# A change to a kernel

A Trainium2 kernel in Tile. Each change is traced through the code before it is run; then its result is given, and at the end why.

## The inputs

From the reference program:

~~~python
D_MODEL = 1024
BATCH = 1
SEQ = 512
DEPTH = 2
HEAD_DIM = 64
ROPE_DIMS = HEAD_DIM // 4
ROPE_THETA = 500000.0
Q_BLOCK = 128
CONV_W = 3
CONV_WIDTH = 512
DIFF_HEADS = 4
DIFF_V_DIM = 2 * HEAD_DIM
NSA_HEADS = 8
NSA_GROUPS = 2
NSA_HPG = NSA_HEADS // NSA_GROUPS
CMP_BLOCK = 32
CMP_STRIDE = 16
SEL_BLOCK = 64
SEL_TOPK = 16
N_LOCAL_SEL = 2
WINDOW = 512
PHI_HIDDEN = 128
BRANCH_WIDTH = 512
N_BRANCHES = 3
D_FF = 2816
ALPHA = (2 * DEPTH) ** 0.25
BETA = (8 * DEPTH) ** -0.25
LN_EPS = 1e-5
NEG = -1e30
BIG = 1e30
COL_SIZES = (CONV_WIDTH, CONV_WIDTH, CONV_WIDTH,
             DIFF_HEADS * 2 * HEAD_DIM, DIFF_HEADS * 2 * HEAD_DIM, DIFF_HEADS * DIFF_V_DIM,
             NSA_HEADS * HEAD_DIM, 6 * NSA_GROUPS * HEAD_DIM, N_BRANCHES * NSA_HEADS,
             N_BRANCHES * D_MODEL)
D_IN = sum(COL_SIZES)
SPLIT_POINTS = tuple(int(c) for c in np.cumsum(COL_SIZES)[:-1])
N_MIXERS = 2
N_A_LAYERS = (DEPTH + 1) // 2
N_B_LAYERS = DEPTH // 2
RMS_EPS = 1e-6
def setup_inputs(seed=0):
    out = dict(first_inputs(seed))
    for name, value in second_inputs(seed + 1).items():
        if name != "x":
            out[name + "_2"] = value
    return out
def setup_inputs(seed=0):
    import zlib
    import numpy as np
    out = dict(_drawn_inputs(seed))
    spreads = {}
    factors = {'diff_lambda': 2.957,
     'diff_subln': 6.569,
     'ffn_conv_b': 3.234,
     'a_gate_b_2': 8.0,
     'b_w1_2': 8.0,
     'b_w2_2': 8.0,
     'b_a0_2': 3.055,
     'b_a1_2': 3.023,
     'b_a2_2': 3.154,
     'b_gn_b_2': 8.0,
     'nsa_cmp_pos': 4.416,
     'a_conv_b_2': 3.256,
     'a_b_out_2': 3.48}
    for name, (base, spread) in spreads.items():
        noise = np.random.default_rng([zlib.crc32(name.encode()), seed]).standard_normal(out[name].shape)
        drawn = base * np.exp(spread * noise) if base else spread * noise
        out[name] = __import__('jax').numpy.asarray(drawn.astype(out[name].dtype))
    for name, factor in factors.items():
        out[name] = (out[name] * factor).astype(out[name].dtype)
    return out
~~~

## The kernel

This version passes the check below. Parts that the changes do not touch are left out, as marked.

~~~python
import math
from contextlib import ExitStack, contextmanager
import numpy as np
import concourse.bass as bass
import concourse.tile as tile
from concourse import mybir
F32 = mybir.dt.float32
F32R = mybir.dt.float32r
I32 = mybir.dt.int32
AF = mybir.ActivationFunctionType
OP = mybir.AluOpType
AX = mybir.AxisListType
S = 512
D = 1024
NT = 4
# ... lines 16 to 23 left out
        self.tiles, self.n = tiles, n
# ... lines 25 to 28 left out
LEADS = dict(ffn=(0, 22, 1), cross=(0, 1, 2), mlp=(0, 1, 2), lru=(8, 9))
# ... lines 30 to 57 left out
def const_cols():
# ... lines 59 to 73 left out
    for nm, a in (("cos", cs), ("sin", sn)):
        a = np.concatenate([a, a], 1).reshape(NT, 128, 16).transpose(1, 0, 2).reshape(128, 64)
        c.add(nm, a)
# ... lines 77 to 87 left out
def vec_cols(p):
# ... lines 89 to 99 left out
    for nm, src in (("lcb", "a_conv_b"), ("bin", "a_b_in"), ("gb", "a_gate_b"), ("lam", "a_lambda"), ("w0", "b_w0"),
                    ("a0", "b_a0"), ("kk", "b_k_k"), ("ka", "b_k_a"), ("rk", "b_r_k"), ("gng", "b_gn_g"), ("gnb", "b_gn_b")):
        c.add(nm, col(g(src).reshape(-1)))
# ... lines 103 to 105 left out
def layout(p):
    a = {"x": np.ascontiguousarray(p["x"][0])}
    cc, vc = const_cols(), vec_cols(p)
    a["cst"], a["vec"] = cc.array(), vc.array()
# ... lines 110 to 113 left out
        rows.append(np.concatenate([p["diff_lambda"][l].reshape(-1), np.tile(p["diff_subln"][l], 4),
                                    np.zeros(256, np.float32)]))
    for l in range(2):
        rows += [p["ln_gains_2"][l, j] for j in range(6)]
    rows += [p["a_b_out_2"][0], p["mem_norm_2"], p["b_gn_g_2"][0], p["b_gn_b_2"][0]]
    a["rows"] = np.ascontiguousarray(np.stack(rows))
    w2 = p["nsa_phi_w2"]
    a["phi2"] = np.ascontiguousarray(np.concatenate([w2, w2], 3))
    for l in range(2):
        w = p["w_in"][l]
        a[f"wq{l}"] = n_units(np.ascontiguousarray(w[:, 3072:3584][:, HP]))
        a[f"wkv{l}"] = n_units(w[:, 3584:4376], 396)
        a[f"wd{l}"] = n_units(w[:, 1536:3072])
        a[f"wa{l}"] = t_units(w[:, 0:1536])
        a[f"wg{l}"] = t_units(w[:, 4376:7448])
        a[f"wphi{l}"] = np.ascontiguousarray(
            p["nsa_phi_w1"][l].reshape(2, 2, 8, 128, 128).transpose(0, 1, 3, 2, 4)).reshape(4, 128, 1024)
        wb = p["w_branch"][l]
        wb = np.stack([wb[0], wb[1], wb[2][HP]])
        a[f"wb{l}"] = np.ascontiguousarray(
            wb.reshape(3, 4, 128, 4, 2, 128).transpose(0, 3, 2, 4, 1, 5)).reshape(12, 128, 1024)
        a[f"wo{l}"] = n_units(p["w_o"][l])
        a[f"wu{l}"] = t_units(p["ffn_w_up"][l])
        a[f"wn{l}"] = n_units(p["ffn_w_down"][l])
    g = lambda n: p[n + "_2"][0]
    a["mem"] = np.ascontiguousarray(p["mem_2"][0])
    a["cst2"] = rwkv_consts()
    a["wli"] = t_units(g("a_w_in"))
    a["wlg"] = np.ascontiguousarray(
        g("a_gate_w").reshape(8, 2, 128, 2, 128).transpose(0, 2, 3, 1, 4)).reshape(8, 128, 512)
    a["wlo"] = n_units(g("a_w_out"))
    wr = g("b_w_rkv")
    a["wrr"], a["wrk"], a["wrv"] = t_units(wr[0]), t_units(wr[1]), n_units(wr[2])
    cols = lambda w: w.reshape(8, 128, -1).transpose(1, 0, 2)
    a["wrwa"] = np.ascontiguousarray(np.concatenate([cols(g("b_w1")), cols(g("b_a1"))], 2)).reshape(1, 128, 1024)
    a["wrg1"] = np.ascontiguousarray(cols(g("b_g1"))).reshape(1, 128, 1024)
    tiles = lambda w: w.reshape(-1, 8, 128).transpose(1, 0, 2)
    a["wrl"] = np.ascontiguousarray(np.concatenate([tiles(g("b_w2")), tiles(g("b_a2"))], 1))
    a["wrg2"] = np.ascontiguousarray(tiles(g("b_g2")))
    a["wro"] = n_units(g("b_w_o"))
    for i in range(2):
        a[f"wcq{i}"] = t_units(p["c_w_q_2"][i])
        a[f"wck{i}"] = t_units(np.ascontiguousarray(p["c_w_kv_2"][i][:, :1024]))
        a[f"wcv{i}"] = n_units(np.ascontiguousarray(p["c_w_kv_2"][i][:, 1024:]))
        a[f"wco{i}"] = n_units(p["c_w_o_2"][i])
        a[f"wmu{i}"] = t_units(p["m_w_up_2"][i])
        a[f"wmd{i}"] = n_units(p["m_w_down_2"][i])
    return a, cc.off, vc.off
class Core:
    def __init__(self, ctx, tc, I, out, coff, voff):
        self.tc, self.nc, self.I, self.out = tc, tc.nc, I, out
        nc = tc.nc
        P = lambda n: ctx.enter_context(tc.tile_pool(name=n, bufs=1))
        self.gb = self.sb = P("gb")
        self.nb, self.rp, self.cfg, self.nph = None, None, {}, 0
        self.wp = P("wp")
        self.ps = ctx.enter_context(tc.tile_pool(name="ps", bufs=1, space=bass.MemoryType.PSUM))
        self.dr = ctx.enter_context(tc.tile_pool(name="dr", bufs=1, space=bass.MemoryType.DRAM))
        self.coff, self.voff, self.led, self.kvd = coff, voff, {}, {}
# ... lines 173 to 179 stand in the diff
        self.ident_r = self.sb.tile([128, 128], F32R, name="ident_r")
        self.mask_r = self.sb.tile([128, 128], F32R, name="mask_r")
        nc.scalar.activation(self.ident_r, self.ident, AF.Copy)
        nc.scalar.activation(self.mask_r, self.c("mask"), AF.Copy)
        self.hsel = self.c("hsel")
    def c(self, n):
        o, w = self.coff[n]
        return self.cst[:, o:o + w]
    def v(self, n, j=None):
        o, w = self.voff[n]
        return self.vec[:, o:o + w] if j is None else self.vec[:, o + j:o + j + 1]
    def t(self, shape, tag, bufs, dt=F32, name=None):
        return self.sb.tile(shape, dt, tag=tag, bufs=self.cfg.get(tag, bufs), name=name or tag)
    def g(self, shape, tag, bufs, dt=F32, name=None):
        return self.gb.tile(shape, dt, tag=tag, bufs=bufs, name=name or tag)
    @contextmanager
    def phase(self, which="sb", **cfg):
        old = getattr(self, which), self.cfg
        self.nph += 1
        with self.tc.tile_pool(name=f"{which}{self.nph}", bufs=1, reuse_waits="tile") as p:
            setattr(self, which, p)
            if which == "sb":
                self.cfg = cfg
            yield
            setattr(self, which, old[0])
            self.cfg = old[1]
    def late(self, ins):
        return self.tc.keep_in_program_order(ins)
    def in_turn(self, ins, prev):
        self.tc.add_manual_dep(ins.ins, prev.ins.name, NOSYNC, reason="order")
    def banks(self, n):
        return [self.bank("mm") for _ in range(min(n, 3))] + [self.bank("av") for _ in range(n - 3)]
    def bank(self, tag):
        return self.ps.tile([128, 512], F32, tag=tag, bufs={"mm": 3, "av": 1, "sc": 2, "tr": 2}[tag], name=tag)
    def row(self, i, w=1024, o=0, tag=None):
        if tag:
            t = self.t([128, w], tag, 1, name="row")
        elif self.nb is not None:
            t = self.nb.tile([128, w], F32, tag="row", bufs=3, name="row")
        else:
            t = self.t([128, w], "pp", 3, name="row")
        self.row_dma(t, i, w, o)
        return t
    def row_dma(self, t, i, w, o):
        src = self.I["rows"]
        self.late(self.nc.sync.dma_start(t, bass.AP(tensor=src.tensor, offset=src.offset + i * 1024 + o,
                                                    ap=[[0, 128], [1, w]])))
    def W(self, name, u):
        nc = self.nc
        w = self.I[name].shape[2]
        st = self.wp.tile([128, w], F32, tag="wst", bufs=2, name="wst")
        nc.sync.dma_start(st, self.I[name][u])
        hi = self.wp.tile([128, w], F32R, tag="whi", bufs=4, name="whi")
        lo = self.wp.tile([128, w], F32R, tag="wlo", bufs=3, name="wlo")
        nc.scalar.activation(hi, st, AF.Copy)
        nc.gpsimd.tensor_sub(lo, st, hi.bitcast(F32))
        return hi, lo
    def W_in(self, name, u, his, los):
        nc = self.nc
        st = self.wp.tile([128, 1024], F32, tag="wst", bufs=2, name="wst")
# ... lines 240 to 274 left out
    def lead(self, name, us, xT):
        w = [self.W(name, u) for u in us]
        pss = [self.bank("mm") for _ in us]
# ... lines 278 to 283 left out
        for u, ps in zip(us, pss):
# ... lines 285 to 289 left out
        ps = self.bank("mm")
# ... lines 291 to 295 left out
    def nmm(self, name, u0, xT, evac, cb=512, nk=8, tail=1, toks=NT, t0=0, tag="mm", side=()):
        pss = self.banks(toks) if tag == "mm" else [self.bank(tag) for _ in range(toks)]
# ... lines 298 to 323 left out
    def rsqrt(self, v, n, iters=3):
# ... lines 325 to 331 left out
        for _ in range(iters):
# ... lines 333 to 336 left out
    def rs1(self, v, n=1.0):
# ... lines 338 to 344 left out
        for _ in range(3):
# ... lines 346 to 360 left out
    def rows(self, name, n=1):
        return Rows([self.g([128, 1024], "x4", 4, name=name) for _ in range(4)], n)
    def newT(self):
        return self.big([128, KC, S], name="xTh"), self.big([128, KC, S], name="xTl")
    def pairs(self, T):
        return [(T[0][:, k, :], T[1][:, k, :]) for k in range(KC)]
    def pair(self, tag):
        return [self.t([128, S], tag, 8, F32R, n) for n in ("ph", "pl")]
    def ln_half(self, x, t, cb, st):
        if cb == 0:
            st[t] = self.g([128, 2, 6], "bst", 4)
        self.nc.vector.bn_stats(st[t][:, cb, :], x[:, t, cb * 512:cb * 512 + 512])
    def skew(self, gen=None):
        for _ in gen or ():
            pass
    def ln_fin(self, x, t, st, g, b, xT):
        nc = self.nc
        mv = self.g([128, 2], "bmv", 4)
        nc.vector.bn_aggr(mv, st[t])
        nm = self.g([128, 1], "rsq", 12)
        nc.vector.tensor_scalar(nm, mv[:, 0:1], -1.0, None, op0=OP.mult)
        ve = self.g([128, 1], "rsq", 12)
        nc.vector.tensor_scalar(ve, mv[:, 1:2], LN_EPS, None, op0=OP.add)
        hs = [x[:, t, i * 512:i * 512 + 512] for i in range(2)]
        for i in range(1 if t == NT - 1 else 2):
            nc.scalar.activation(hs[i], hs[i], AF.Identity, bias=nm)
            nc.gpsimd.tensor_mul(hs[i], hs[i], g[:, i * 512:i * 512 + 512])
        rs = self.rs1(ve)
        yield
        if t == NT - 1:
            nc.vector.scalar_tensor_tensor(hs[1], hs[1], nm, g[:, 512:1024], op0=OP.add, op1=OP.mult)
        for i in range(2):
            nc.vector.scalar_tensor_tensor(hs[i], hs[i], rs, b[:, i * 512:i * 512 + 512], op0=OP.mult, op1=OP.add)
        yield
        if xT is not None:
            self.to_T(x[:, t, :], xT, t)
    def rope(self, z, t, heads):
        nc = self.nc
        cs, sn = self.c("cos")[:, t * 16:t * 16 + 16], self.c("sin")[:, t * 16:t * 16 + 16]
        shp = list(heads.shape[:-1]) + [16]
        if len(shp) == 3:
            cb = cs.unsqueeze(1).to_broadcast(shp)
            sb = sn.unsqueeze(1).to_broadcast(shp)
        else:
            cb = cs.unsqueeze(1).unsqueeze(1).to_broadcast(shp)
            sb = sn.unsqueeze(1).unsqueeze(1).to_broadcast(shp)
        m1 = self.t(shp, "rope", 4)
        m2 = self.t(shp, "rope", 4)
        h = heads[..., 0:16]
        nc.vector.tensor_mul(m1, h, cb)
        nc.vector.tensor_mul(m2, h, sb)
        nc.vector.tensor_sub(heads[..., 0:8], m1[..., 0:8], m2[..., 8:16])
        nc.vector.tensor_add(heads[..., 8:16], m2[..., 0:8], m1[..., 8:16])
    def mixer(self, l, xT, x, xsrc):
        nc = self.nc
        merged = self.rows("merged", 2)
        zkv = self.big([128, NT, 792], F32, "zkv")
        zq = self.big([128, NT, 512], F32, "zq")
        for cb in range(2):
            def ev(t, ps, cb=cb):
                nc.scalar.activation(zkv[:, t, cb * 396:cb * 396 + 396], ps, AF.Copy)
            self.nmm(f"wkv{l}", cb * 4, xT, ev, cb=396)
        mT = self.mem_tiles(l)
# ... lines 424 to 437 stand in the diff
            o = (3 + 2 * kind) * 128
            nc.gpsimd.tensor_copy(V[kind], zkv[:, :, o:o + 128])
            ps = self.bank("tr")
            for t in range(NT):
                o = (2 + 2 * kind) * 128
                nc.tensor.transpose(ps[:, t * 128:t * 128 + 128], zkv[:, t, o:o + 128], self.ident)
            self.split(kTh[kind], kTl[kind], ps)
        kc_h = self.t([128, 2, 32], "kch", 1, F32R)
        kc_l = self.t([128, 2, 32], "kcl", 1, F32R)
        for g in range(2):
            r = slice((1 - g) * 64, (1 - g) * 64 + 64)
            for k_ in (kc_h, kc_l):
                nc.gpsimd.memset(k_[r, g, :].bitcast(F32), 0.0)
        vc = self.t([128, 128], "vc", 1)
        wphi = [[self.t([128, 512], "q", 8, name="wphi") for _ in range(4)] for _ in range(2)]
        for a in range(2):
            for c in range(4):
                self.late(nc.sync.dma_start(wphi[a][c], self.I[f"wphi{l}"][2 * a + c // 2][:, c % 2 * 512:c % 2 * 512 + 512]))
        for a in range(2):
            KK = self.t([128, 2, 528], "pp", 3, name="KK")
            nc.vector.memset(KK[:, :, 511:528], 0.0)
            ps = self.bank("tr")
            for t in range(NT):
                nc.tensor.transpose(ps[:, t * 128:t * 128 + 128], zkv[:, t, a * 128:a * 128 + 128], self.ident)
            for g in range(2):
                r = slice(64 * g, 64 * g + 64)
                nc.scalar.activation(KK[0:64, g, 0:512], ps[r], AF.Copy)
                nc.vector.tensor_copy(KK[64:128, g, 0:511], ps[r, 1:512])
            kp = self.t([128, 16, 2, 32], "pp", 3, name="kp")
            for g in range(2):
                nc.vector.tensor_tensor(
                    kp[:, :, g, :],
                    bass.AP(tensor=KK.tensor, offset=KK[:, g, :].offset,
                            ap=[KK.ap[0], [2, 16], [16, 32]]),
                    self.v(f"pos{l}{a}").unsqueeze(2).to_broadcast([128, 16, 32]), op=OP.add)
            hp = self.bank("av")
            for c in range(16):
                nc.tensor.matmul(hp[:, 0:64], wphi[a][c // 4][:, c % 4 * 128:c % 4 * 128 + 128],
                                 kp[:, c].rearrange("p g n -> p (g n)"), start=c == 0, stop=c == 15)
            w2 = self.t([128, 128], "phi2", 1)
            nc.gpsimd.dma_start(w2, self.I["phi2"][l, a])
            if a == 0:
                ht = self.t([128, 64], "ht", 1)
                nc.scalar.activation(ht, hp[:, 0:64], AF.Gelu)
                kps = self.bank("sc")
                nc.tensor.matmul(kps[:, 0:64], w2, ht, start=True, stop=True)
                for g in range(2):
                    r = slice(g * 64, g * 64 + 64)
                    self.split(kc_h[r, g], kc_l[r, g], kps[r, g * 32:g * 32 + 32])
            else:
                ht = self.t([128, 2, 4, 32], "pc", 1, name="ht2")
                for g in range(2):
                    nc.scalar.activation(
                        ht[:, g], hp[:, g * 32:g * 32 + 32].unsqueeze(1).to_broadcast([128, 4, 32]), AF.Gelu)
                vps = self.bank("sc")
                for g in range(2):
                    nc.tensor.matmul(vps[:, g * 64:g * 64 + 64], ht[:, g].rearrange("p a b -> p (a b)"),
                                     w2[:, 0:64], start=True, stop=True)
                nc.scalar.activation(vc, vps[:, 0:128], AF.Copy)
# ... lines 497 to 506 left out
        pct = [self.bank("tr") for _ in range(2)]
        for i in range(NT):
# ... lines 509 to 527 left out
            nc.vector.tensor_mul(ri, ri, gate[:, 0::3, i])
# ... lines 529 to 532 left out
        pcT = [self.t([128, S], "pt", 9, name="pcT") for _ in range(2)]
# ... lines 534 to 538 left out
        for j in range(4):
            av = self.bank("av")
            c32 = slice(j * 32, j * 32 + 32)
            for kind in range(2):
                PT = []
                for g in range(2):
# ... lines 545 to 549 left out
                    nc.vector.tensor_mul(rg, rg, gate[:, 3 * h + 1 + kind, :])
# ... lines 551 to 630 left out
        for h in range(4):
# ... lines 632 to 641 left out
            ss = self.g([128, NT], "sm4", 8)
            nc.scalar.activation(sq, av, AF.Square)
            nc.vector.tensor_reduce(ss, sq.rearrange("p (i d) -> p i d", i=4), axis=AX.X, op=OP.add)
            nc.vector.tensor_scalar(ss, ss, 1.0 / 128, LN_EPS, op0=OP.mult, op1=OP.add)
            rr = self.rsqrt(ss, NT)
# ... lines 647 to 742 left out
    def ffn(self, l, x, xT, pre=None):
# ... lines 744 to 746 left out
        def up(j):
# ... lines 748 to 759 left out
            nb = 9 if tag == "pt" else 8
            hh, hl = self.t([128, S], tag, nb, F32R, "hh"), self.t([128, S], tag, nb, F32R, "hl")
# ... lines 762 to 764 left out
        xT2 = self.newT()
        st = {}
        if pre is not None:
            work = self.workset()
        def down(gi):
            js = list(groups[gi])
            fin = gi == 2
            for cb in range(2):
                nu = len(js) // 2
                u0 = cb * 11 + js[0] // 2
                def evac(t, ps, cb=cb):
                    s = slice(cb * 512, cb * 512 + 512)
                    if gi == 0:
                        nc.vector.scalar_tensor_tensor(x[:, t, s], x[:, t, s], ALPHA, ps, op0=OP.mult, op1=OP.add)
                    else:
                        nc.vector.tensor_add(x[:, t, s], x[:, t, s], ps)
                    if fin:
                        self.ln_half(x, t, cb, st)
                        if cb == 1:
                            self.skew(fin_row(t))
                if fin and cb == 1:
                    self.tokens([hs[j] for j in js], kept, evac)
                    continue
                kept = []
                def keep(i):
                    kept.extend(self.W_in(f"wn{l}", 11 + js[0] // 2 + i, *self.halves(KEEP["ffn"][i])))
                self.nmm(f"wn{l}", u0, [hs[j] for j in js], evac, nk=len(js),
                         side=[lambda i=i: keep(i) for i in range(nu)] if fin else ())
            if fin:
                self.skew()
        def fin_row(t):
            yield from self.ln_fin(x, t, st, g, b, None if pre is not None else xT2)
            if pre is not None:
                yield from self.pre_norm(x, t, pre, work[t], xT2)
        self.lead(f"wu{l}", LEADS["ffn"], xT)
        for j in range(10):
            up(j)
        down(0)
        for j in range(10, 18):
            up(j)
        down(1)
        for j in range(18, 22):
            up(j)
        down(2)
        return x, self.pairs(xT2)
    def load_x(self):
        nc = self.nc
        x = self.rows("x")
        xT = self.newT()
        for t in range(NT):
            nc.sync.dma_start(x[:, t, :], self.I["x"][t * 128:t * 128 + 128, :])
            self.to_T(x[:, t, :], xT, t)
        return x, self.pairs(xT)
    def square(self, src, ss, i):
        j = self.nb.tile([128, 512], F32, tag="junk", bufs=1, name="junk")
        self.nc.scalar.activation(j[:, :src.shape[1]], src, AF.Square, accum_out=ss[:, i:i + 1])
    def rms(self, ss, n, eps):
        v = self.g([128, 1], "rsq", 12)
        self.nc.vector.tensor_scalar(v, ss[:, 0:1], ss[:, 1:2], n * eps, op0=OP.add, op1=OP.add)
# ... lines 824 to 830 stand in the diff
            e = nc.gpsimd if i == 0 else nc.vector
            e.tensor_mul(work[i], x[:, t, s], g[:, s])
        rs = self.rms(ss, D, RMS_EPS)
        yield
        dg = self.nb.tile([128, 128], F32, tag="dg", bufs=2, name="dg")
        nc.vector.tensor_scalar(dg, self.ident, rs, None, op0=OP.mult)
        ts = slice(t * 128, t * 128 + 128)
        for b in range(2):
            ps = self.bank("tr")
            for k in range(4):
                nc.tensor.matmul(ps[:, k * 128:k * 128 + 128], work[b][:, k * 128:k * 128 + 128], dg,
                                 start=True, stop=True)
            p3 = ps.rearrange("p (k t) -> p k t", k=4)
            if len(sink) == 2:
                self.split(sink[0][:, 4 * b:4 * b + 4, ts], sink[1][:, 4 * b:4 * b + 4, ts], p3)
            else:
                nc.scalar.activation(sink[0][:, 4 * b:4 * b + 4, ts], p3, AF.Copy)
    def post(self, x, t, work, ss):
        rs = self.rms(ss, D, RMS_EPS)
        yield
        for i in range(2):
            s = slice(i * 512, i * 512 + 512)
            self.nc.vector.scalar_tensor_tensor(x[:, t, s], work[i], rs, x[:, t, s], op0=OP.mult, op1=OP.add)
    def workset(self):
        return [[self.nb.tile([128, 512], F32, tag="work", bufs=8, name="work") for _ in range(2)] for _ in range(NT)]
    def out_proj(self, name, yT, x, post_g, pre_g, sink, bias=None, tiles=None):
        nc = self.nc
        work = self.workset()
# ... lines 859 to 865 stand in the diff
                self.square(ps, ss[t], cb)
                nc.vector.tensor_mul(work[t][cb], ps, gp[:, s])
            else:
                nc.vector.tensor_add(work[t][cb], ps, bo[:, s])
                self.square(work[t][cb], ss[t], cb)
                nc.gpsimd.tensor_mul(work[t][cb], work[t][cb], gp[:, s])
            if cb == 1:
                self.skew(fin_row(t))
        def fin_row(t):
            yield from self.post(x, t, work[t], ss[t])
            yield from self.pre_norm(x, t, gn, work[t], sink)
        if len(yT) == 2:
            for h in range(2):
                for cb in range(2):
                    self.nmm(name, 4 * cb, yT[h], lambda t, ps, cb=cb: ev(cb, t, ps), tail=1 if cb == 0 else 3,
                             toks=2, t0=2 * h)
                self.skew()
        else:
            self.two_pass(name, yT, ev, tiles)
        self.skew()
    def mem_tiles(self, i):
        nc = self.nc
        mT = [[self.t([128, 2, 256], "pt", 9, F32R, "memT") for _ in range(2)] for _ in range(4)]
        if i == 0:
            tmp = lambda n: self.t([128, 512], "tmp", 5, name=n)
            g = [tmp("row") for _ in range(2)]
            for b in range(2):
                self.row_dma(g[b], ROW_MEM, 512, b * 512)
            for t in range(2):
                ss = self.g([128, 2], "rsq", 12)
                w = []
                junk = self.t([128, 512], "pt", 9, name="junk")
                for b in range(2):
                    w.append(tmp("mem"))
                    nc.sync.dma_start(w[b], self.I["mem"][t * 128:t * 128 + 128, b * 512:b * 512 + 512])
                    nc.scalar.activation(junk, w[b], AF.Square, accum_out=ss[:, b:b + 1])
                rs = self.rms(ss, D, RMS_EPS)
                for b in range(2):
                    nc.vector.scalar_tensor_tensor(w[b], w[b], rs, g[b], op0=OP.mult, op1=OP.mult)
                    ps = self.bank("tr")
                    for k in range(4):
                        nc.tensor.transpose(ps[:, k * 128:k * 128 + 128], w[b][:, k * 128:k * 128 + 128], self.ident)
                    p3 = ps.rearrange("p (k t) -> p k t", k=4)
                    for k2 in range(2):
                        m = mT[2 * b + k2]
                        ts = slice(t * 128, t * 128 + 128)
                        self.split(m[0][:, :, ts], m[1][:, :, ts], p3[:, 2 * k2:2 * k2 + 2, :])
            self.memd = self.dr.tile([8, 128, 512], F32, name="memd")
        for a in range(8):
            v = mT[a // 2][a % 2].rearrange("p k t -> p (k t)").bitcast(F32)
            if i == 0:
                nc.sync.dma_start(self.memd[a], v)
            else:
                nc.sync.dma_start(v, self.memd[a])
        return [(mT[k // 2][0][:, k % 2], mT[k // 2][1][:, k % 2]) for k in range(8)]
    def mem_proj(self, i, mk):
        nc = self.nc
        tmp = lambda n: self.t([128, 512], "tmp", 5, name=n)
        kd = self.dr.tile([128, KC, 256], F32, name=f"kd{i}")
# ... lines 925 to 956 left out
        self.lead(f"wcq{i}", LEADS["cross"], xT)
        for m in range(8):
            ps = self.tmm(f"wcq{i}", m, xT)
            qs.append(self.pair("qqqqkkkk"[m]))
            self.split(qs[m][0], qs[m][1], ps, 1.0 / 16)
            if 2 <= m < 6:
                self.mem_split(kv, m - 2)
        o = []
        for h in range(4):
            P = self.t([128, NT, 256], "pp", 3, name="Pc")
            mx = self.g([128, NT], "sm4", 8)
            rs = self.g([128, NT], "sm4", 8)
            for t in range(NT):
                ts = slice(t * 128, t * 128 + 128)
                sc = self.bank("sc")
                for c in range(2):
                    m = 2 * h + c
                    self.mm3(sc[:, :256], qs[m][0][:, ts], qs[m][1][:, ts], kT[:, 0, m, :], kT[:, 1, m, :],
                             c == 0, c == 1)
                nc.vector.tensor_reduce(mx[:, t:t + 1], sc[:, :256], axis=AX.X, op=OP.max, negate=True)
                nc.scalar.activation(P[:, t, :], sc[:, :256], AF.Exp, bias=mx[:, t:t + 1], accum_out=rs[:, t:t + 1])
            ri = self.g([128, NT], "sm4", 8)
            nc.vector.reciprocal(ri, rs)
            for t in range(NT):
                nc.vector.tensor_scalar(P[:, t, :], P[:, t, :], ri[:, t:t + 1], None, op0=OP.mult)
            PT = []
            for kc in range(2):
                ps = self.bank("tr")
                for t in range(NT):
                    nc.tensor.transpose(ps[:, t * 128:t * 128 + 128], P[:, t, kc * 128:kc * 128 + 128], self.ident)
                PT.append(self.pair("pt"))
                self.split(PT[kc][0], PT[kc][1], ps)
            for c in range(2):
                m = 2 * h + c
                s = slice(m * 128, m * 128 + 128)
                ps = self.bank("mm")
                for kc in range(2):
                    self.mm3(ps, V[:, 0, kc, s], V[:, 1, kc, s], PT[kc][0], PT[kc][1], kc == 0, kc == 1)
                o.append(self.pair("qqqqkkkk"[m]))
                self.split(o[m][0], o[m][1], ps)
        T2 = self.newT()
        hold = []
        def tiles(i):
            if i % 2 == 0:
                hold.append(self.big([128, 2, 2, 1024], name="wres"))
            a = hold[-1][:, i % 2]
            return [a[:, 0]], [a[:, 1]]
        self.out_proj(f"wco{i}", o, x, post_g, pre_g, T2, tiles=[lambda i=i: tiles(i) for i in range(4)])
        return self.pairs(T2)
    def mlp(self, i, x, xT, post_g, pre_g, sink):
        nc = self.nc
        ends = [6, 12, 18, 22, 26, 32]
        groups = [range(a, b) for a, b in zip([0] + ends, ends)]
        hs = {}
        def up(j):
            ps = self.tmm(f"wmu{i}", j, xT)
            r = self.t([128, 512], "tmp", 5, name="relu")
            nc.scalar.activation(r, ps, AF.Relu)
            nc.vector.tensor_mul(r, r, ps)
# ... lines 1016 to 1022 stand in the diff
            sink.append(self.big([128, KC, S], F32, "hn"))
        def down(gi):
            js = list(groups[gi])
            fin = gi == len(groups) - 1
            nu = len(js) // 2
            for cb in range(2):
                def evac(t, ps, cb=cb):
                    if gi == 0:
                        nc.scalar.activation(work[t][cb], ps, AF.Copy)
                    else:
                        nc.vector.tensor_add(work[t][cb], work[t][cb], ps)
                    if fin:
                        self.square(work[t][cb], ss[t], cb)
                        nc.gpsimd.tensor_mul(work[t][cb], work[t][cb], gp[:, cb * 512:cb * 512 + 512])
                    if fin and cb == 1:
                        self.skew(fin_row(t))
                if fin and cb == 1:
                    self.tokens([hs[j] for j in js], kept, evac)
                    continue
                kept = []
                def keep(a):
                    kept.extend(self.W_in(f"wmd{i}", 16 + js[0] // 2 + a, *self.halves(KEEP["mlp"][a])))
                self.nmm(f"wmd{i}", cb * 16 + js[0] // 2, [hs[j] for j in js], evac, nk=len(js),
                         side=[lambda a=a: keep(a) for a in range(nu)] if fin else ())
            if fin:
                self.skew()
        def fin_row(t):
            yield from self.post(x, t, work[t], ss[t])
            if sink:
                yield from self.pre_norm(x, t, gn, work[t], sink)
            else:
                nc.sync.dma_start(self.out[t * 128:t * 128 + 128, :], x[:, t, :])
        self.lead(f"wmu{i}", LEADS["mlp"], xT)
        done = 0
        for gi, g in enumerate(groups):
            for j in range(done, min(g[-1] + 3, 32)):
                up(j)
            done = min(g[-1] + 3, 32)
            down(gi)
    def rglru(self, x, xT):
        nc = self.nc
        lam = self.v("lam")
        z = self.t([128, 8], "sm8", 8)
        s = self.t([128, 8], "sm8", 8)
        s2 = self.t([128, 8], "sm8", 8)
        p = self.t([128, 8], "sm8", 8)
        nc.vector.tensor_scalar(z, lam, -1.0, None, op0=OP.mult)
        nc.vector.tensor_max(s, z, lam)
        nc.scalar.activation(s, s, AF.Exp, scale=-1.0)
        nc.vector.tensor_scalar(p, s, 2.0, None, op0=OP.add)
        nc.vector.reciprocal(p, p)
        nc.vector.tensor_mul(s, s, p)
        nc.vector.tensor_mul(s2, s, s)
        nc.vector.tensor_scalar(p, s2, 1.0 / 17, 1.0 / 15, op0=OP.mult, op1=OP.add)
        nc.vector.tensor_mul(p, p, s2)
        for c in (13, 11, 9, 7, 5, 3):
            nc.vector.scalar_tensor_tensor(p, p, 1.0 / c, s2, op0=OP.add, op1=OP.mult)
        nc.vector.scalar_tensor_tensor(p, p, 1.0, s, op0=OP.add, op1=OP.mult)
        nc.vector.tensor_scalar(z, z, 0.0, None, op0=OP.max)
        sp = self.t([128, 8], "lru", 4)
        nc.vector.scalar_tensor_tensor(sp, p, 2.0, z, op0=OP.mult, op1=OP.add)
        m4 = self.t([128, 8], "lru", 4)
        p2 = self.t([128, 8], "lru", 4)
        nc.vector.tensor_scalar(m4, sp, -4.0, None, op0=OP.mult)
        nc.vector.tensor_scalar(p2, sp, 2.0, None, op0=OP.mult)
        hb = self.t([128, 16], "lru", 4)
        nc.vector.tensor_scalar(hb, self.v("gb"), 0.5, None, op0=OP.mult)
        yT = self.newT()
        self.lead("wli", LEADS["lru"], xT)
        tmp = lambda nm: self.t([128, 512], "tmp", 5, name=nm)
# ... lines 1093 to 1103 left out
                    nc.vector.scalar_tensor_tensor(cv[:, d:], u[:, :512 - d], self.v(f"lc{3 - d}", m), cv[:, d:],
                                                   op0=OP.mult, op1=OP.add)
                conv.append(cv)
                cs.append(self.pair("k"))
                self.split(cs[c][0], cs[c][1], cv)
            st[h] = conv, cs
        conv_in(0)
        last = None
        for h in range(4):
            if h < 3:
                conv_in(h + 1)
            conv, cs = st[h]
            gts = {}
            act = []
            for g in range(2):
                hi, lo = self.W("wlg", 4 * g + h)
                for c in range(2):
                    m = 2 * h + c
                    ps = self.bank("sc")
                    for k in range(2):
                        sl = slice((2 * c + k) * 128, (2 * c + k) * 128 + 128)
                        self.mm3(ps, hi[:, sl], lo[:, sl], cs[k][0], cs[k][1], k == 0, k == 1)
                    gt = self.t([128, 512], "pt", 9, name="gt")
                    act.append(nc.scalar.activation(gt, ps, AF.Tanh, scale=0.5, bias=hb[:, 8 * g + m:8 * g + m + 1]))
                    gts[g, c] = gt
            if last is not None:
                for a in act:
                    self.in_turn(a, last)
            aa, sqs = [], []
            for c in range(2):
                m = 2 * h + c
                a = self.t([128, 512], "q", 8, name="a")
                sq = tmp("sq")
                act.append(nc.scalar.activation(a, gts[0, c], AF.Exp, scale=m4[:, m:m + 1], bias=m4[:, m:m + 1]))
                act.append(nc.scalar.activation(sq, gts[0, c], AF.Tanh, scale=p2[:, m:m + 1], bias=p2[:, m:m + 1]))
                aa.append(a)
                sqs.append(sq)
            for c in range(2):
                last = nc.scalar.activation(sqs[c], sqs[c], AF.Sqrt)
                for a in act:
                    self.in_turn(last, a)
                act = [last]
            for c in range(2):
                m = 2 * h + c
                a, sq = aa[c], sqs[c]
                nc.vector.scalar_tensor_tensor(sq, a, 1.0, sq, op0=OP.add, op1=OP.mult)
                nc.vector.scalar_tensor_tensor(gts[1, c], gts[1, c], 1.0, conv[c], op0=OP.add, op1=OP.mult)
                nc.gpsimd.tensor_mul(sq, sq, gts[1, c])
                hh = self.t([128, 512], "q", 8, name="h")
                nc.vector.tensor_tensor_scan(hh, a, sq, 0.0, op0=OP.mult, op1=OP.add)
                ps = self.tmm("wli", m, xT)
                y = tmp("y")
                ins = nc.scalar.activation(y, ps, AF.Gelu_apprx_tanh, bias=self.v("bin", m))
                self.in_turn(ins, last)
                last = ins
                nc.vector.tensor_mul(hh, hh, y)
                self.split(yT[0][:, m, :], yT[1][:, m, :], hh, 0.5)
        T2 = self.newT()
        self.out_proj("wlo", self.pairs(yT), x, ROW_G + 1, ROW_G + 2, T2, bias=ROW_BOUT,
                      tiles=[lambda g=g: self.halves(g) for g in (["k"] * 4, ["k"] * 4, ["pt"] * 4, ["q"] * 4)])
# ... lines 1164 to 1170 stand in the diff
        K["off"] = cst[:, 384:416]
# ... lines 1172 to 1180 stand in the diff
        ma, dd = four("MA"), four("D")
        K["M"], K["A"] = ([ma[:, (2 * j + i) * 256:(2 * j + i + 1) * 256] for i in range(2)] for j in range(2))
        K["D"] = [dd[:, i * 512:i * 512 + 512].rearrange("p (u s) -> p u s", u=16) for i in range(2)]
        nc.gpsimd.memset(dd, 0.0)
        K["wa"], K["g"] = ([a[:, 0:512], a[:, 512:1024]] for a in (four("wa", F32R), four("hg", F32R)))
        K["tmp"] = self.t([128, 64], "itmp", 1)
        iv = K["iv"] = self.t([128, 256], "iv", 1)
        b = [self.big([128, KC, S], F32R, f"mx{i}") for i in range(3)]
        b3 = hn.rearrange("p k s -> p (k s)")
        q = lambda a, i, n: a[:, i * 512:(i + n) * 512]
        E = [self.t([128, 2048], "wse", 2) for _ in range(2)]
        K["SB"] = [[self.t([128, 64], "SB", 16) for _ in range(2)] for _ in range(8)]
        def mix(j, k):
            m = self.t([128, 512], "ea", 4, name="mix")
            nc.scalar.activation(m, hn[:, k, :], AF.Copy, scale=om[:, 8 * j + k:8 * j + k + 1])
            nc.vector.scalar_tensor_tensor(m[:, 1:], hn[:, k, :S - 1], self.v(f"mu{j}", k), m[:, 1:],
                                           op0=OP.mult, op1=OP.add)
            return m
        def mixT(j, out, ks, a, o):
            for i, k in enumerate(ks):
                m = mix(j, k)
                out.append((a[:, o + 2 * i, :], a[:, o + 2 * i + 1, :]))
                self.split(*out[-1], m)
        def raw(name):
            w = self.wp.tile([128, 1024], F32, tag="wst", bufs=2, name="wraw")
            nc.sync.dma_start(w, self.I[name][0])
            return w
        K["kr"] = [[self.rp.tile([128, 2, 256], F32, tag="rk", bufs=16, name="kr") for _ in range(8)]
                   for _ in range(2)]
        def evac(m, i, ps):
            for h in range(2):
                nc.scalar.activation(K["kr"][h][m][:, i, :], ps[:, h * 256:h * 256 + 256], AF.Copy)
        mk, mr, mv = [], [], []
        mixT(2, mk, range(4), b[0], 0)
        mixT(2, mk, range(4, 8), b[1], 0)
        ss = self.bank("sc")
        self.lead_k("wrk", range(3), mk)
        w = raw("wrwa")
        hid = self.bank("av")
        for m in range(8):
            ps = self.tmm("wrk", m, mk)
            evac(m, 0, ps)
            sq = self.t([128, 512], "ksq", 2)
            nc.scalar.activation(sq, ps, AF.Square, scale=self.v("kk", m))
            for h in range(2):
                nc.tensor.matmul(ss[64 * h:64 * h + 64, 0:256], sel(m), sq[:, h * 256:h * 256 + 256],
                                 start=m == 0, stop=m == 7)
            for k in range(2 * m - 6, 2 * m - 4) if 3 <= m <= 6 else ():
                for h, j in ((0, 1), (1, 4)):
                    nc.tensor.matmul(hid[64 * h:64 * h + 64], w[:, k * 128 + 64 * h:k * 128 + 64 * h + 64],
                                     mix(j, k), start=k == 0, stop=k == 7)
            if m == 3:
                mixT(0, mr, range(4), b[2], 0)
        f = self.t([128, S], "ea", 4, name="hidf")
        nc.scalar.activation(f[0:64], hid[0:64], AF.Tanh)
        nc.scalar.activation(f[64:128], hid[64:128], AF.Copy)
        self.split(K["wa"][0], K["wa"][1], f)
        mixT(0, mr, range(4, 8), b[0], 0)
        sv = self.t([128, 256], "eb", 4, name="sv")
        nc.vector.tensor_scalar(sv, ss[:, 0:256], 1e-30, None, op0=OP.max)
# ... lines 1241 to 1263 left out
        ps = self.bank("mm")
# ... lines 1265 to 1267 left out
        nc.scalar.activation(f, ps, AF.Tanh, scale=0.5)
# ... lines 1269 to 1283 left out
        oT = [[None] * 8 for _ in range(2)]
# ... lines 1285 to 1315 left out
    def lead_k(self, name, us, xT):
        w = [self.W(name, u) for u in us]
        pss = [self.bank("mm") for _ in us]
# ... lines 1319 to 1322 left out
        for u, ps in zip(us, pss):
            self.led[name, u] = ps
    def rsqrt_w(self, y, v):
# ... lines 1326 to 1328 left out
        for _ in range(3):
# ... lines 1330 to 1339 left out
    def rwkv_prep(self, c, h, after):
        nc, K = self.nc, self.rk
        mm = nc.tensor.matmul
        cc = lambda nm: K[nm][:, c:c + 1]
# ... lines 1344 to 1355 left out
        ps = self.bank("sc")
# ... lines 1357 to 1386 left out
        nc, K = self.nc, self.rk
# ... lines 1388 to 1410 left out
        nc, K = self.nc, self.rk
# ... lines 1412 to 1419 left out
        tmp = K["tmp"]
# ... lines 1421 to 1436 left out
    def rwkv_inverse2(self, u, sts):
        nc, K = self.nc, self.rk
# ... lines 1439 to 1457 left out
        for i in range(16):
            for r, _ in hf:
                mm(p3[r, i], X[r, i], Z1[r, i], start=True, stop=True)
        for i in range(16):
            for r, _ in quads:
                mm(p2[r, i], Z1[r, i], X[r, i], start=True, stop=True)
        a11 = self.t([128, 16, 32], "ksq", 2, name="A11")
        for r, _ in hf:
# ... lines 1466 to 1479 left out
    def rwkv_steps(self, u, sts):
        nc, K = self.nc, self.rk
        h, c0 = u // 2, u % 2 * 4
        banks, last_mm = [self.bank("mm") for _ in range(2)], {}
# ... lines 1484 to 1531 left out
    def rwkv_post(self, q0, h, sts):
        nc, K = self.nc, self.rk
        b4 = lambda ap: ap.unsqueeze(2).to_broadcast([128, 4, 64])
        f = lambda nm: self.t([128, 256], "eb", 4, name=nm)
# ... lines 1536 to 1549 left out
        for i, s in enumerate(sts):
# ... lines 1551 to 1566 left out
            oT = self.rp.tile([128, 2, 256], F32R, tag="rk", bufs=16, name="oT")
# ... lines 1568 to 1572 left out
def build(tc, I, out, coff, voff, stop=None, start=None):
    with ExitStack() as ctx:
# ... lines 1575 to 1582 left out
        for l in (range(2) if start is None else ()):
# ... lines 1584 to 1587 left out
            if l == 1:
                nbs.enter_context(k.phase("nb"))
# ... lines 1590 to 1612 left out
        if start != "xc0":
            with nbs:
                if start == "x1":
                    nbs.enter_context(k.phase("nb"))
# ... lines 1617 to 1628 left out
        else:
            with k.phase("nb"):
# ... lines 1631 to 1635 left out
        with k.phase("rp"):
            with k.phase():
                x, oT = k.rwkv(x, hn, spill)
            with k.phase("nb"):
# ... lines 1640 to 1642 left out
        with k.phase("nb"):
# ... lines 1644 to 1660 left out
~~~

## The check

Each version is built for the chip and then run in the instruction-level simulator with its race detector on. The run must end, and the outputs must be finite and agree with the reference within bounds. A version can fail by a data race, a semaphore race, a deadlock, NaN or inf, wrong values, a read of memory that it has not written, or a refusal by the build. The simulator fills memory that was never written with NaN and refuses most reads of bytes that still belong to an earlier tile. Tile gives a tile its slot at its first write; tiles of one tag take their slots in the order in which the code first writes them, while other ready work may be reordered; a deadlock over slots is found when the kernel is built.

## Change 1, to the kernel above

~~~diff
--- before.py
+++ after.py
@@ -173,7 +173,9 @@
         nco = sum(n for _, n in coff.values())
         nve = sum(n for _, n in voff.values())
         self.cst = self.gb.tile([128, nco], F32, name="cst")
-        self.vec = self.sb.tile([128, nve], F32, name="vec")
+        self.vec = self.sb.tile([128, nve + 24], F32, name="vec")[:, :nve]
+        g = self.gb.tile([128, 24 * (NT + 2)], F32, name="gates")
+        self.gates = [g[:, 24 * a:24 * b] for a, b in ((0, NT), (NT, NT + 1), (NT + 1, NT + 2))]
         nc.sync.dma_start(self.cst, I["cst"])
         nc.gpsimd.dma_start(self.vec, I["vec"])
         self.ident = self.c("ident")
@@ -424,14 +426,14 @@
         def evq(t, ps):
             nc.scalar.activation(zq[:, t, :], ps, AF.Copy)
         self.nmm(f"wq{l}", 0, xT, evq)
-        gate = self.t([128, 24, NT], "gate", 1)
+        gate = self.gates[0].rearrange("p (g t) -> p g t", t=NT)
         kTh = [self.t([128, S], "k", 8, F32R, "kTh") for _ in range(2)]
         kTl = [self.t([128, S], "k", 8, F32R, "kTl") for _ in range(2)]
         V = [self.t([128, NT, 128], "k", 8, name="V") for _ in range(2)]
         for t in range(NT):
             z6 = zkv[:, t, 0:768].rearrange("p (k g d) -> p k g d", k=6, g=2)
             self.rope(zkv, t, z6[:, 0::2])
-            gt = self.t([128, 24], "gt", 2)
+            gt = self.gates[1 + t % 2]
             nc.scalar.activation(gt, zkv[:, t, 768:792], AF.Tanh, scale=0.5)
             nc.vector.tensor_scalar(gate[:, :, t], gt, 0.5, 0.5, op0=OP.mult, op1=OP.add)
         for kind in range(2):
@@ -824,7 +826,7 @@
         return self.rs1(v, n)
     def pre_norm(self, x, t, g, work, sink):
         nc = self.nc
-        ss = self.nb.tile([128, 2], F32, tag="ss2", bufs=10, name="ss")
+        ss = self.nb.tile([128, 2], F32, tag="ss2", bufs=16, name="ss")
         for i in range(2):
             s = slice(i * 512, i * 512 + 512)
             self.square(x[:, t, s], ss, i)
@@ -859,7 +861,7 @@
         gp = self.row(post_g)
         gn = self.row(pre_g) if pre_g is not None else None
         bo = self.row(bias) if bias is not None else None
-        ss = [self.nb.tile([128, 2], F32, tag="ss2", bufs=10, name="ss") for _ in range(NT)]
+        ss = [self.nb.tile([128, 2], F32, tag="ss2", bufs=16, name="ss") for _ in range(NT)]
         def ev(cb, t, ps):
             s = slice(cb * 512, cb * 512 + 512)
             if bo is None:
@@ -1016,7 +1018,7 @@
             hs[j] = self.pair("qk"[j % 2])
             self.split(hs[j][0], hs[j][1], r)
         work = self.workset()
-        ss = [self.nb.tile([128, 2], F32, tag="ss2", bufs=10, name="ss") for _ in range(NT)]
+        ss = [self.nb.tile([128, 2], F32, tag="ss2", bufs=16, name="ss") for _ in range(NT)]
         gp = self.row(post_g)
         gn = self.row(pre_g) if pre_g is not None else None
         if sink == []:
@@ -1164,7 +1166,7 @@
         return self.pairs(T2)
     def rwkv(self, x, hn, xsrc):
         nc = self.nc
-        cst = self.t([128, 496], "cst2", 1)
+        cst = self.t([128, 512], "cst2", 1)[:, :496]
         nc.gpsimd.dma_start(cst, self.I["cst2"])
         K = self.rk = {}
         K["scan"], K["gmask"] = cst[:, 0:256], cst[:, 256:384]
@@ -1172,9 +1174,9 @@
         sel = lambda m: cst[:, 430 - 2 * m:494 - 2 * m]
         for nm, src, a, b in (("w0h", "w0", 0.5, 0.0), ("a0h", "a0", 0.5, 0.0), ("nkk", "kk", -1.0, 0.0),
                               ("ka1", "ka", 0.5, 0.0), ("ka2", "ka", -0.5, 1.0)):
-            K[nm] = self.t([128, 8], "lru", 5)
+            K[nm] = self.t([128, 8], "lru", 8)
             nc.vector.tensor_scalar(K[nm], self.v(src), a, b, op0=OP.mult, op1=OP.add)
-        om = self.t([128, 48], "om", 1)
+        om = self.t([128, 64], "om", 1)[:, :48]
         o = self.voff["mu0"][0]
         nc.vector.tensor_scalar(om, self.vec[:, o:o + 48], -1.0, 1.0, op0=OP.mult, op1=OP.add)
         four = lambda name, dt=F32: self.g([128, 1024], "x4", 4, dt, name)
~~~

### Trace

1. Hunks in order.
 - `__init__`: `vec` gains 24 columns behind a `[:, :nve]` slice. A new `gb` tile "gates" of 24*6 = 144 columns is cut into `self.gates`.
 - `mixer`: `gate` and `gt` leave the phase pool (tags "gate" bufs 1, "gt" bufs 2) for pieces of "gates".
 - `pre_norm`, `out_proj`, `mlp`: tag "ss2" goes from 10 to 16 slots.
 - `rwkv`: "cst2" is 512 wide and cut to 496; "lru" goes from 5 to 8 slots; "om" is 64 wide and cut to 48.
 - No PSUM bank, explicit semaphore or engine choice is touched.

2. `vec`. `nc.gpsimd.dma_start(self.vec, I["vec"])` now has a destination of nve columns with row pitch nve+24. Source and destination shapes still agree, because `nve = sum(n for _, n in voff.values())`. Is any pad column read? `v` returns `self.vec[:, o:o + w]`, with o and w from `voff`, so no index passes nve. `rwkv` reads `self.vec[:, o:o + 48]` with o = `self.voff["mu0"][0]`, and `self.v(f"mu{j}", k)` reads the same run; that bound is the old one. Slicing a slice is ordinary access-pattern work: dim 0 still steps one row of the tensor, which is what the Trainium skill's SBUF page requires of an engine operand. The 24 NaN columns have no reader.

3. "gates" bounds. With NT = 4 the pairs are (0,4), (4,5), (5,6), giving columns 0:96, 96:120, 120:144. The tile has 24*6 = 144 columns, so the last piece ends exactly at the edge. The pieces are disjoint.

4. `gate` layout. `self.gates[0].rearrange("p (g t) -> p g t", t=NT)` turns 96 columns into [128, 24, 4], with element (g, t) at 4g + t. The old `[128, 24, NT]` tile had the same inner strides. `gate[:, :, t]` for t = 0 writes 0, 4, ..., 92; t = 1 writes 1, 5, ..., 93; t = 3 writes 3, 7, ..., 95. After four trips all 96 are written. Readers: `gate[:, 0::3, i]` takes g = 0, 3, ..., 21, eight columns; `gate[:, 3 * h + 1 + kind, :]` takes four contiguous values, at most index 23 for h = 7, kind = 1. All are inside and all were written. Any further readers in the omitted lines keep the same name, shape and indexing.

5. `gt` reuse. Trip 0 uses columns 96:120, trip 1 uses 120:144, trip 2 returns to 96:120. ScalarE writes by `nc.scalar.activation(gt, zkv[:, t, 768:792], AF.Tanh, scale=0.5)` and VectorE reads by `nc.vector.tensor_scalar(gate[:, :, t], gt, ...)`. Could the Tanh of trip 2 overwrite columns that trip 0's VectorE read has not finished with? Formerly slot rotation guarded this; now both are accesses to one live tile. Tile records RAW, WAR and WAW from a tile's access history and emits the semaphores, so trip 2's write waits for trip 0's read. This code is in no critical section. If overlap is judged coarsely, the three pieces only gain extra waits in program order, which form no cycle.

6. Second layer. `mixer` runs for l = 0 and l = 1 (`for l in (range(2) if start is None else ())`), and "gates" lives in `gb` throughout. Does l = 1 overwrite gates still being read by l = 0? The reads `nc.vector.tensor_mul(ri, ri, gate[:, 0::3, i])` and `nc.vector.tensor_mul(rg, rg, gate[...])` come earlier in the trace on the same tile; the l = 1 `tensor_scalar` is a recorded write after them. The Tanh into `gt` likewise follows l = 0's last `gt` read. No l = 1 value is read before its own write: each `gate[:, :, t]` is written in the t loop ahead of the score loops.

7. Slots and deadlock for "gates". The tile is asked for once with `bufs=1` from `gb` and never again, so nothing waits for its slot. Tags "gate" and "gt" lose both their users in the printed lines, which removes two slot waits and adds none. The local `g` in `__init__` does not replace method `self.g`, and `c`, `v`, `t` remain methods. Inside `mixer`, `self.gates` is a new name with no printed collision.

8. "ss2". All three printed requesters say 16, so the tag has one count within each `nb` pool. `out_proj` holds four and `pre_norm` takes one per row: eight per call. With 16 slots two calls' worth can be live; a ninth tile previously had to wait less than an eleventh, and now the first wait moves from tile 11 to tile 17. More slots only remove slot waits of this tag. Writes before reads: `self.square(ps, ss[t], cb)` fills column cb through `accum_out=ss[:, i:i + 1]`, for 0 and 1, before `rms` reads `ss[:, 0:1]` and `ss[:, 1:2]`. A fresh slot with NaN is therefore never read unwritten.

9. "cst2". `dma_start(cst, self.I["cst2"])` fills the 496 columns of the slice, the input's width before. Largest printed reader: `cst[:, 430 - 2 * m:494 - 2 * m]` with m = 0 ends at 494; m = 7 gives 416:480. `cst[:, 384:416]` and `cst[:, 0:256]` are inside. Columns 496:512 have no reader, since `cst` is the sliced name.

10. "lru" in `rwkv`. Five names are allocated and each is kept in `K`. Old count 5 exactly held them; 8 leaves three slots idle. `rglru` asks for the same tag with 4, but `rwkv` is called under its own `with k.phase():`, and the old pair was already 5 and 4. No idle slot is addressed.

11. "om". `nc.vector.tensor_scalar(om, self.vec[:, o:o + 48], ...)` has 48 columns on both sides. Reader: `om[:, 8 * j + k:8 * j + k + 1]`; j = 4, k = 7 gives column 39, and j up to 5 would give 47. Inside the slice. Dropping the whole-tile handle is not a release of bytes: the same function already keeps only slices of `four("wa", F32R)`.

12. Space. Growth in `gb` is 96 + 576 bytes per partition. The mixer phase gives back 384 + 192, so it nets 96. Six more "ss2" slots cost 48 bytes raw, or 192 if each is padded to 32. The `rwkv` phase adds 672 + 64 + 64 + 96 = 896 bytes. The totals need omitted lines (`big`, inner tiles, `nve`), so no sum can be formed. Growth is under 1 KiB of about 208 KiB. This stays an open, small risk.

13. Operand legality. All new pieces are fp32 in SBUF, start at column multiples of 4 bytes, and span 128 partitions from partition 0. The `gate[:, :, t]` output has step 4 in SBUF as before. VectorE and ScalarE may access all of them.

14. Weighing. No ordering, bounds or initialisation fault survives. The riskiest new access is the Tanh into `self.gates[1 + t % 2]` at trip 2 and again in layer 1, closed by Tile's dependency on `nc.vector.tensor_scalar(gate[:, :, t], gt, ...)`. The remaining doubt is a refusal for lack of space. The forecast is a pass.

Verdict before the run: it passes the check (chance of passing: 85 in 100).

### Result

The version passed the check. It also gave the right result on a Trainium2 chip.

## Why change 1 passed

A near version deadlocked:

~~~text
DeadlockException: Deadlock detected!
Tile gates_68 (needed by I-652, InstTensorScalarPtr from kernel.py::437) is waiting for a slot of tag 'gates' (without tag= or offset=, a tile's tag is its name) of pool 'gb' (bufs=1); all of that tag's slots are held by gates_69.
Tile pc_901 (needed by I-902, InstTensorTensor from kernel.py::519) is waiting for a slot of tag 'pc' (without tag= or offset=, a tile's tag is its name) of pool 'sb1' (bufs=1); all of that tag's slots are held by pc_872.
[cut]
~~~

From that version to this one:

~~~diff
--- before.py
+++ after.py
@@ -175,5 +175,6 @@
         self.cst = self.gb.tile([128, nco], F32, name="cst")
         self.vec = self.sb.tile([128, nve + 24], F32, name="vec")[:, :nve]
-        self.gates = [self.gb.tile([128, n], F32, name="gates") for n in (24 * NT, 24, 24)]
+        g = self.gb.tile([128, 24 * (NT + 2)], F32, name="gates")
+        self.gates = [g[:, 24 * a:24 * b] for a, b in ((0, NT), (NT, NT + 1), (NT + 1, NT + 2))]
         nc.sync.dma_start(self.cst, I["cst"])
         nc.gpsimd.dma_start(self.vec, I["vec"])
~~~

The place that could most easily have broken is the allocation in `__init__`. `g = self.gb.tile([128, 24 * (NT + 2)], F32, name="gates")` makes one tile, and `self.gates` holds three disjoint column ranges of it: 0:96, 96:120 and 120:144. One tile needs one slot.

The near version made three tiles, all `name="gates"` with no `tag=`, in pool `gb` with `bufs=1`. The message states the rule: without `tag=` or `offset=`, a tile's tag is its name, so the three shared one slot. A slot is given at the first write, and the first write to any of the three is the Tanh into `gt`, likely gates_69. The next line, `nc.vector.tensor_scalar(gate[:, :, t], gt, 0.5, 0.5, ...)`, line 437 of the near version by the diffs' line counts and so I-652, reads `gt` and makes the first write of `gate`, gates_68. It needs the slot that gates_69 holds, and gates_69 cannot be released before that same instruction reads it. The `pc` wait in the message is likely a consequence.

With one tile, that instruction needs no second slot. Tile orders the reuse of each range by tracking the accesses.

The trace in hindsight. The forecast was right. Step 7 decided it: "The tile is asked for once with `bufs=1` from `gb` and never again, so nothing waits for its slot." It did not name the default tag or the three-tile form that deadlocks, and step 14 ranked the Tanh reuse as riskier; the near version's run shows the slot to be the sharper risk. The column bounds, the `gate` indices, the 494 end of `sel`, and the 672 and 896 byte sums all recount.

Step 12 rested on left-out lines and formed no total; the pass settles that space sufficed. Step 4's further readers and the head range also rested on left-out lines. The chip run gave the right result too.

To carry over. When several long-lived buffers are moved into a `bufs=1` pool, check whether they share a tag through a common `name=`, and whether one instruction reads one of them while making the first write of another. Disjoint slices of a single tile need only one slot.
